# PEER gate matrices: one-hots and gate rows moved from fp32 to bf16, the gate split into three bf16 parts, built per pair of batches

A Trainium2 kernel in raw Bass, reviewed for correctness before it was run.

## The reference

~~~python
import jax
import jax.numpy as jnp
from jax import lax
import numpy as np
D_MODEL = 1024
BATCH = 1
SEQ = 512
DEPTH = 1
D_MIX = D_MODEL
RMS_EPS = 1e-6
MLSTM_HEADS = 4
MLSTM_DQK = 128
MLSTM_DV = 128
MLSTM_CHUNK = 64
MLA_HEADS = 4
MLA_Q_RANK = 256
MLA_KV_RANK = 128
MLA_NOPE = 128
MLA_ROPE = 64
MLA_DV = 128
MLA_DQK = MLA_NOPE + MLA_ROPE
ATTN_Q_BLOCK = 128
ROPE_THETA = 10000.0
PEER_HEADS = 8
PEER_N_KEYS = 128
PEER_N_EXPERTS = PEER_N_KEYS * PEER_N_KEYS
PEER_D_KEY = 256
PEER_TOPK = 16
PEER_TOKEN_BLOCK = 128
IN_SPLITS = (
    MLSTM_HEADS * MLSTM_DQK,
    MLSTM_HEADS * MLSTM_DQK,
    MLSTM_HEADS * MLSTM_DV,
    MLSTM_HEADS * MLSTM_DV,
    MLSTM_HEADS,
    MLSTM_HEADS,
    MLA_Q_RANK,
    MLA_KV_RANK,
    MLA_ROPE,
)
D_IN = sum(IN_SPLITS)
kernel_name = 'hybrid_mlstm_mla_peer_layer'
def rms_norm(x, g):
    xf = x.astype(jnp.float32)
    y = xf * lax.rsqrt(jnp.mean(xf * xf, axis=-1, keepdims=True) + RMS_EPS)
    return (y * g.astype(jnp.float32)).astype(x.dtype)
def mlstm_group(mq, mk, mv, mo, mi, mf, b_i, b_f, norm_g):
    B, S, _ = mq.shape
    H, L = MLSTM_HEADS, MLSTM_CHUNK
    NC = S // L
    f32 = jnp.float32
    def heads(t, d):
        return t.reshape(B, S, H, d).transpose(0, 2, 1, 3).astype(f32)
    q = heads(mq, MLSTM_DQK)
    k = heads(mk, MLSTM_DQK) * (MLSTM_DQK ** -0.5)
    v = heads(mv, MLSTM_DV)
    i_pre = jnp.moveaxis((mi + b_i).astype(f32), -1, 1)
    log_f = jax.nn.log_sigmoid(jnp.moveaxis((mf + b_f).astype(f32), -1, 1))
    def to_chunks(t):
        return jnp.moveaxis(t.reshape(B, H, NC, L, *t.shape[3:]), 2, 0)
    causal = jnp.tril(jnp.ones((L, L), dtype=bool))
    def chunk_step(carry, xs):
        C, n, m = carry
        qc, kc, vc, ic, fc = xs
        b = jnp.cumsum(fc, axis=-1)
        a = b + m[..., None]
        D = b[..., :, None] - b[..., None, :] + ic[..., None, :]
        D = jnp.where(causal, D, -jnp.inf)
        m_t = jnp.maximum(a, jnp.max(D, axis=-1))
        Dw = jnp.exp(D - m_t[..., None])
        aw = jnp.exp(a - m_t)
        s = jnp.einsum('bhtd,bhsd->bhts', qc, kc) * Dw
        num = aw[..., None] * jnp.einsum('bhtd,bhde->bhte', qc, C) + jnp.einsum('bhts,bhse->bhte', s, vc)
        den = aw * jnp.einsum('bhtd,bhd->bht', qc, n) + jnp.sum(s, axis=-1)
        h = num / jnp.maximum(jnp.abs(den), jnp.exp(-m_t))[..., None]
        bL = b[..., -1]
        g = bL[..., None] - b + ic
        m_new = jnp.maximum(bL + m, jnp.max(g, axis=-1))
        decay = jnp.exp(bL + m - m_new)
        w = jnp.exp(g - m_new[..., None])
        C_new = decay[..., None, None] * C + jnp.einsum('bhs,bhsd,bhse->bhde', w, kc, vc)
        n_new = decay[..., None] * n + jnp.einsum('bhs,bhsd->bhd', w, kc)
        return (C_new, n_new, m_new), h
    init = (jnp.zeros((B, H, MLSTM_DQK, MLSTM_DV), f32),
            jnp.zeros((B, H, MLSTM_DQK), f32),
            jnp.zeros((B, H), f32))
    xs = (to_chunks(q), to_chunks(k), to_chunks(v), to_chunks(i_pre), to_chunks(log_f))
    _, h = lax.scan(chunk_step, init, xs)
    h = jnp.moveaxis(h, 0, 2).reshape(B, H, S, MLSTM_DV).transpose(0, 2, 1, 3)
    h = rms_norm(h, norm_g.reshape(H, MLSTM_DV)).reshape(B, S, H * MLSTM_DV)
    return (jax.nn.sigmoid(mo.astype(f32)) * h).astype(mq.dtype)
def apply_rope(t, cos, sin):
    nope, rp = t[..., :MLA_NOPE], t[..., MLA_NOPE:]
    half = MLA_ROPE // 2
    r1, r2 = rp[..., :half], rp[..., half:]
    rot = jnp.concatenate([r1 * cos - r2 * sin, r1 * sin + r2 * cos], axis=-1)
    return jnp.concatenate([nope, rot], axis=-1)
def mla_group(cq, ckv, kr, positions, cq_g, w_uq, ckv_g, w_ukv, q_g, k_g):
    B, S, _ = cq.shape
    H = MLA_HEADS
    f32 = jnp.float32
    q = (rms_norm(cq, cq_g) @ w_uq).reshape(B, S, H, MLA_DQK)
    kv = (rms_norm(ckv, ckv_g) @ w_ukv).reshape(B, S, H, MLA_NOPE + MLA_DV)
    k_nope, v = kv[..., :MLA_NOPE], kv[..., MLA_NOPE:]
    k_rope = jnp.broadcast_to(kr[:, :, None, :], (B, S, H, MLA_ROPE))
    k = jnp.concatenate([k_nope, k_rope], axis=-1)
    q = rms_norm(q, q_g)
    k = rms_norm(k, k_g)
    inv_freq = ROPE_THETA ** (-jnp.arange(0, MLA_ROPE, 2, dtype=f32) / MLA_ROPE)
    ang = positions.astype(f32)[..., None] * inv_freq
    cos = jnp.cos(ang)[:, :, None, :].astype(q.dtype)
    sin = jnp.sin(ang)[:, :, None, :].astype(q.dtype)
    q = apply_rope(q, cos, sin).transpose(0, 2, 1, 3)
    k = apply_rope(k, cos, sin).transpose(0, 2, 1, 3)
    v = v.transpose(0, 2, 1, 3)
    QB = ATTN_Q_BLOCK
    NB = S // QB
    scale = MLA_DQK ** -0.5
    key_pos = jnp.arange(S)
    def attend(args):
        q_blk, bi = args
        sc = jnp.einsum('bhqd,bhkd->bhqk', q_blk, k).astype(f32) * scale
        q_pos = bi * QB + jnp.arange(QB)
        sc = jnp.where(key_pos[None, :] <= q_pos[:, None], sc, -jnp.inf)
        p = jax.nn.softmax(sc, axis=-1).astype(v.dtype)
        return jnp.einsum('bhqk,bhkd->bhqd', p, v)
    q_blocks = jnp.moveaxis(q.reshape(B, H, NB, QB, MLA_DQK), 2, 0)
    o = lax.map(attend, (q_blocks, jnp.arange(NB)))
    o = jnp.moveaxis(o, 0, 2).reshape(B, H, S, MLA_DV).transpose(0, 2, 1, 3)
    return o.reshape(B, S, H * MLA_DV)
def peer(h, w_q, keys_1, keys_2, u_table, v_table):
    B, S, D = h.shape
    T = B * S
    TB = PEER_TOKEN_BLOCK
    K = PEER_TOPK
    half = PEER_D_KEY // 2
    def block(xb):
        qry = (xb @ w_q).reshape(TB, PEER_HEADS, PEER_D_KEY)
        s1 = jnp.einsum('thd,nd->thn', qry[..., :half], keys_1)
        s2 = jnp.einsum('thd,nd->thn', qry[..., half:], keys_2)
        v1, i1 = lax.top_k(s1, K)
        v2, i2 = lax.top_k(s2, K)
        cand = (v1[..., :, None] + v2[..., None, :]).reshape(TB, PEER_HEADS, K * K)
        sc, ci = lax.top_k(cand, K)
        idx = (jnp.take_along_axis(i1, ci // K, axis=-1) * PEER_N_KEYS
               + jnp.take_along_axis(i2, ci % K, axis=-1))
        gate = jax.nn.softmax(sc.astype(jnp.float32), axis=-1)
        act = jax.nn.gelu(jnp.einsum('thed,td->the', u_table[idx], xb).astype(jnp.float32), approximate=False)
        return jnp.einsum('the,thed->td', (gate * act).astype(xb.dtype), v_table[idx])
    y = lax.map(block, h.reshape(T // TB, TB, D))
    return y.reshape(B, S, D).astype(h.dtype)
def setup_inputs(seed: int = 0) -> dict:
    key = jax.random.key(seed)
    ks = jax.random.split(key, 24)
    f32 = jnp.float32
    def normal(k, shape, scale):
        return jax.random.normal(k, shape, f32) * scale
    def gain(k, shape):
        return 1.0 + 0.02 * jax.random.normal(k, shape, f32)
    x = jax.random.normal(ks[0], (BATCH, SEQ, D_MODEL), f32)
    offsets = jax.random.randint(ks[1], (BATCH, 1), 0, 1024, dtype=jnp.int32)
    positions = (offsets + jnp.arange(SEQ, dtype=jnp.int32)[None, :]).astype(jnp.int32)
    return {
        'x': x,
        'positions': positions,
        'attn_norm_g': gain(ks[2], (DEPTH, D_MODEL)),
        'w_in': normal(ks[3], (DEPTH, D_MODEL, D_IN), D_MODEL ** -0.5),
        'b_igate': normal(ks[4], (DEPTH, MLSTM_HEADS), 0.1),
        'b_fgate': jnp.linspace(3.0, 6.0, MLSTM_HEADS, dtype=f32)[None, :] + normal(ks[5], (DEPTH, MLSTM_HEADS), 0.1),
        'mlstm_norm_g': gain(ks[6], (DEPTH, MLSTM_HEADS * MLSTM_DV)),
        'cq_norm_g': gain(ks[7], (DEPTH, MLA_Q_RANK)),
        'w_uq': normal(ks[8], (DEPTH, MLA_Q_RANK, MLA_HEADS * MLA_DQK), MLA_Q_RANK ** -0.5),
        'ckv_norm_g': gain(ks[9], (DEPTH, MLA_KV_RANK)),
        'w_ukv': normal(ks[10], (DEPTH, MLA_KV_RANK, MLA_HEADS * (MLA_NOPE + MLA_DV)), MLA_KV_RANK ** -0.5),
        'q_norm_g': gain(ks[11], (DEPTH, MLA_DQK)),
        'k_norm_g': gain(ks[12], (DEPTH, MLA_DQK)),
        'w_out': normal(ks[13], (DEPTH, D_MIX, D_MODEL), D_MIX ** -0.5),
        'ffn_norm_g': gain(ks[14], (DEPTH, D_MODEL)),
        'peer_w_q': normal(ks[15], (DEPTH, D_MODEL, PEER_HEADS * PEER_D_KEY), D_MODEL ** -0.5),
        'peer_keys_1': normal(ks[16], (DEPTH, PEER_N_KEYS, PEER_D_KEY // 2), (PEER_D_KEY // 2) ** -0.5),
        'peer_keys_2': normal(ks[17], (DEPTH, PEER_N_KEYS, PEER_D_KEY // 2), (PEER_D_KEY // 2) ** -0.5),
        'peer_u': normal(ks[18], (DEPTH, PEER_N_EXPERTS, D_MODEL), D_MODEL ** -0.5),
        'peer_v': normal(ks[19], (DEPTH, PEER_N_EXPERTS, D_MODEL), PEER_HEADS ** -0.5),
    }
def reference(x, positions, attn_norm_g, w_in, b_igate, b_fgate, mlstm_norm_g, cq_norm_g, w_uq,
              ckv_norm_g, w_ukv, q_norm_g, k_norm_g, w_out, ffn_norm_g, peer_w_q, peer_keys_1,
              peer_keys_2, peer_u, peer_v):
    split_idx = [int(s) for s in np.cumsum(IN_SPLITS)[:-1]]
    for l in range(DEPTH):
        h = rms_norm(x, attn_norm_g[l])
        proj = h @ w_in[l]
        mq, mk, mv, mo, mi, mf, cq, ckv, kr = jnp.split(proj, split_idx, axis=-1)
        y_m = mlstm_group(mq, mk, mv, mo, mi, mf, b_igate[l], b_fgate[l], mlstm_norm_g[l])
        y_a = mla_group(cq, ckv, kr, positions, cq_norm_g[l], w_uq[l], ckv_norm_g[l], w_ukv[l],
                        q_norm_g[l], k_norm_g[l])
        mixed = jnp.concatenate([y_m.astype(x.dtype), y_a.astype(x.dtype)], axis=-1)
        x = x + mixed @ w_out[l]
        h = rms_norm(x, ffn_norm_g[l])
        x = x + peer(h, peer_w_q[l], peer_keys_1[l], peer_keys_2[l], peer_u[l], peer_v[l])
    return x
_drawn_inputs = setup_inputs
def setup_inputs(seed=0):
    import zlib
    import numpy as np
    out = dict(_drawn_inputs(seed))
    spreads = {}
    factors = {'b_igate': 64.0,
     'mlstm_norm_g': 26.317,
     'cq_norm_g': 6.922,
     'ckv_norm_g': 5.536,
     'q_norm_g': 6.882,
     'k_norm_g': 6.886,
     'ffn_norm_g': 8.0}
    for name, (base, spread) in spreads.items():
        noise = np.random.default_rng([zlib.crc32(name.encode()), seed]).standard_normal(out[name].shape)
        drawn = base * np.exp(spread * noise) if base else spread * noise
        out[name] = jnp.asarray(drawn.astype(out[name].dtype))
    for name, factor in factors.items():
        out[name] = (out[name] * factor).astype(out[name].dtype)
    return out
~~~

## The kernel before

This version passed the check below.

Parts that the change does not touch are left out, as marked.

~~~python
import itertools
from contextlib import ExitStack
import concourse.bass as bass
import numpy as np
from concourse import mybir
F32 = mybir.dt.float32
F32R = mybir.dt.float32r
I32 = mybir.dt.int32
U32 = mybir.dt.uint32
ALU = mybir.AluOpType
ACT = mybir.ActivationFunctionType
AX_X = mybir.AxisListType.X
P = 128
D = 1024
S = 512
TB = S // P
KD = D // P
H = 4
DH = 128
ROPE = 64
HALF = ROPE // 2
DQK = DH + ROPE
QR, KVR = 256, 128
D_IN = 4 * H * DH + 2 * H + QR + KVR + ROPE
COL_G = 4 * H * DH
NW = D_IN - COL_G
N_Q = 2 * H
N_KV = N_Q + QR
N_KR = N_KV + KVR
UNIT = 2 * DH
UNITS = COL_G // UNIT
EPS = 1e-6
PH = 8
NK = 128
TOPK = 16
NEG = -1e30
LOWEST = -3.0e38
TWO_PI = 2.0 * np.pi
MAGIC = 1.5 * 2.0**23
RUNS = []
# ... lines 41 to 49 left out
CAND = _pos
C_ID, C_IOTA, C_MIN, C_NEG, C_FREQ, C_GQ, C_GK = 0, 128, 256, 384, 512, 544, 736
C_OFF = 928
C_W = 960
PACK = float(2**15)
V_ATT, V_ML, V_CQ, V_CKV, V_BI, V_BF = 0, 8, 12, 14, 15, 16
V_W = 17
E_BLOCKS = NK
GROUP = 4
PAIR = 2 * GROUP
V_RING = 8
GROUPS = E_BLOCKS // GROUP
KEPT = 3
SAVED = E_BLOCKS - KEPT * GROUP
ND = S - P
NE = 32
NA = ND - NE
T1 = P + NE
SLOTS = PH * TOPK
CHUNK = 32
CHUNKS = NA // CHUNK
BATCH = 4
BATCHES = NA // BATCH
PRE_BODY, PRE_TRIPS = 4, 18
MAIN_BODY, MAIN_TRIPS = 8, 6
OH_RING = 4
RING = 4
MAIN_BATCHES = 16
PER_BLOCK = 3 * KD
PER_BATCH = MAIN_BODY * PER_BLOCK // MAIN_BATCHES
BATCHES_IN = [(2 * j, 2 * j + 1) for j in range(MAIN_BODY)]
PRE = PRE_BODY * PRE_TRIPS
POST = PRE + MAIN_BODY * MAIN_TRIPS
POOL_FIRST, SHARE_FROM = 16, 20
Z_BANKS = 2
POST_ADDS = 1
LEAD = 3
assert E_BLOCKS - POST == 2 * RING and PRE_BODY == RING and MAIN_BODY % RING == 0
assert MAIN_BATCHES * MAIN_TRIPS >= BATCHES > MAIN_BATCHES * (MAIN_TRIPS - 1) and MAIN_BATCHES * BATCH == 2 * CHUNK
EXP_TRIP, TRI_TRIP = PRE_TRIPS - 3, PRE_TRIPS - 2
NORM_AT, TAB_AT = 62, 68
SHARED = list(range(SHARE_FROM, POST, 2))
DOTS = [""] * POST + ["aa"] * 4 + [""] * 4
for _n in range(POST):
    if _n + 2 in SHARED:
        DOTS[_n] = "aa"
for _n in [*range(PRE - 25, PRE, 2), *range(PRE + 1, PRE + 32, 2), PRE + 4, PRE + 14, PRE + 24]:
    DOTS[_n] += "b"
for _n in [*range(PRE - 14, PRE, 4), *range(PRE + 32, POST)]:
    DOTS[_n] += "a"
U_DOTS = SLOTS + NE
GATHERS = 2 * U_DOTS
for _n in range(POST + 4, E_BLOCKS):
    DOTS[_n] = "w" * POST_ADDS
ALL_DOTS = "".join(DOTS)
assert ALL_DOTS.count("b") == NE
assert ALL_DOTS.count("a") == SLOTS
ALL_DOTS += "w" * (NE - ALL_DOTS.count("w")) + "v" * SLOTS
ORDER = [(kind, ALL_DOTS[:x].count(kind)) for x, kind in enumerate(ALL_DOTS)]
def dots_before(n):
    return len("".join(DOTS[:n]))
DOTS_PRE = dots_before(PRE)
GELU_TRIP = 4
ADDS_LEFT = GATHERS - dots_before(E_BLOCKS)
ADD_GROUPS = GROUPS - 2
def adds_of(g):
    return g * ADDS_LEFT // ADD_GROUPS - (g - 1) * ADDS_LEFT // ADD_GROUPS if g <= ADD_GROUPS else 0
assert "b" not in "".join(DOTS[PRE + GELU_TRIP * MAIN_BODY:])
PIECE_SIZE = 1800
CHOOSE_SIZES = (400, 2400, 1000, 3100, 1000, 1900, 600, 3350, 3350, 3350, 3350, 200, 400, 700)
Y_BANKS = (4, 5, 6, 7, 2, 3, 0, 1)
LAG_T, LAG_V = 2, 4
# ... lines 122 to 162 left out
JOBS = front_jobs()
INDEX = {name: n for n, (name, _) in enumerate(JOBS)}
ENGINE_OF = dict(JOBS)
NTH = {name: sum(e == eng for _, e in JOBS[: n + 1]) for n, (name, eng) in enumerate(JOBS)}
D_OFF = [0, 512, 896, 1152]
D_ALL = 1280
MID = 11
WO_AT = 5
LAST_OF_UNIT = [(n, h) for n in ("mq", "mk") for h in (1, 3)] + [(n, i, TB - 1) for n in ("mv", "mo") for i in (0, 1)]
def build(nc, a):
    ctx = ExitStack()
    with ctx:
        base = 16512
        def at(name, kb, shape, dt=F32):
            return nc.alloc_sbuf_tensor_at(name, shape, dt, offset=base + int(kb * 1024))
        def sem(name):
            return ctx.enter_context(nc.semaphore(name))
        fence = ctx.enter_context(nc.sbuf_tensor("whole_sbuf", [P, (212800 // 4)], F32))
        ps = ctx.enter_context(nc.psum_tensor("banks", [P, 8, 512], F32))
# ... lines 182 to 236 left out
        mix_lo = at("mix_lo", 81.5, [P, KD, S], F32R)
        w_out = at("w_out", 134, [P, KD, D])
        wo_lo = at("wo_lo", 134, [P, KD, D], F32R)
        wo_hi_a = at("wo_hi_a", 97.5, [P, 5, D], F32R)
        wo_hi_b = at("wo_hi_b", 50, [P, KD - 5, D], F32R)
        wo_hi = [wo_hi_a[:, k, :] if k < 5 else wo_hi_b[:, k - 5, :] for k in range(KD)]
        ffn_gain = at("ffn_gain", 38, [P, D])
        h2_nat = at("h2_nat", 182, [P, 3, D])
        H2_SLOT = (0, 1, 2, 1)
        h2_hi = at("h2_hi", 22, [P, KD, S], F32R)
        h2_lo = at("h2_lo", 166, [P, KD, S], F32R)
        wq_raw = [at(f"wq_raw{i}", kb, [P, KD, UNIT]) for i, kb in enumerate((42, 117.5, 106))]
        wq_hi = [at(f"wq_hi{i}", kb, [P, KD, UNIT], F32R) for i, kb in enumerate((126, 66))]
        wq_lo = [at(f"wq_lo{i}", kb, [P, KD, UNIT], F32R) for i, kb in enumerate((194, 74))]
        qryT = at("qryT", 186, [P, 3, S])
        keysT = at("keysT", 206.25, [P, 2, NK])
        best_v = at("best_v", 86, [P, 2, TB, PH, TOPK])
        best_i = at("best_i", 90, [P, 2, TB, PH, TOPK], U32)
        best_tmp = at("best_tmp", 94, [P, 2, NK])
        u_raw = at("u_raw", 118, [P, 4, KD, P])
        u_hi = at("u_hi", 134, [P, 4, KD, P], F32R)
        u_lo = at("u_lo", 54, [P, 4, KD, P], F32R)
        act_out = at("act_out", 104, [P, RING, NA])
        stage = [at(f"stage{i}", kb, [P, NK, CHUNK]) for i, kb in enumerate((38, 150))]
        oh2 = at("oh2", 70, [P, OH_RING, BATCH, NK])
        gate_rows = at("gate_rows", 78, [P, OH_RING, BATCH, NK])
        cand = at("cand", 70, [P, PH, CAND])
        pay = at("pay", 71.75, [P, PH, CAND])
        picked = at("picked", 73.5, [P, PH // 2, TOPK, CAND])
        pay_f = at("pay_f", 94, [P, 2, PH, TOPK])
        cand_tmp = at("cand_tmp", 95, [P, PH, CAND])
        sc_i = at("sc_i", 97.5, [P, PH, TOPK], U32)
        sc_f = at("sc_f", 98, [P, PH, TOPK])
        e_f = at("e_f", 98.5, [P, PH, TOPK])
        e_i = at("e_i", 99, [P, 3, PH, TOPK], I32)
        tops = at("tops", 100.5, [P, PH])
        sc_v = at("sc_v", 101, [P, TB, PH, TOPK])
        sums = at("sums", 103, [P, TB, PH])
        tri = at("tri", 190.5, [P, TB - 1, 3, SLOTS])
        tab = at("tab", 186, [P, 3, ND])
        opened = at("opened", 103.25, [P, len(SHARED)])
        h2x = at("h2x", 182, [P, D])
        idx1n = at("idx1n", 103.5, [P, SLOTS], I32)
        idx1 = at("idx1", 19.875, [P, NE], I32)
        z1 = at("z1", 203, [P, NE])
        g1 = at("g1", 103.125, [P, NE])
        fold = at("fold", 203.125, [P, NE])
        acc_b = at("acc_b", 182, [P, D])
        idx0 = at("idx0", 20, [P, SLOTS], I32)
        z0 = at("z0", 20.5, [P, SLOTS])
        g0 = at("g0", 21, [P, SLOTS])
        w0 = at("w0", 21.5, [P, SLOTS])
        ROW_KB = {kb: at(f"rows_{kb}", kb, [P, D]) for kb in (110, 114, 195, 199, 38, 42, 46, 50, 162, 118, 122, 126, 130, 34, 177)}
        WIDE, MAIN, POST_KB, LATE = (110, 114, 195, 199, 38, 42, 46, 50), (110, 114, 195, 199), (162, 110, 114), (118, 122, 126, 130, 34, 177)
        U_WIDE = DOTS_PRE // len(WIDE) * len(WIDE)
        POST_TURNS = 3
        U_LATE = U_DOTS + POST_TURNS * len(POST_KB)
        U_SLOT = [WIDE[s % len(WIDE)] if s < U_WIDE else MAIN[s % len(MAIN)] if s < U_DOTS
                  else POST_KB[(s - U_DOTS) % len(POST_KB)] if s < U_LATE
                  else (LATE + POST_KB)[(s - U_LATE) % (len(POST_KB) + len(LATE))] for s in range(len(ORDER))]
        U_ROWS = len(WIDE)
        U_NTH = [U_SLOT[:s].count(U_SLOT[s]) for s in range(len(ORDER))]
        U_BEFORE = [max([x for x in range(s) if U_SLOT[x] == U_SLOT[s]], default=None) for s in range(len(ORDER))]
        V_KB = (38, 42, 46, 50, 62, 66, 54, 58)
# ... lines 301 to 312 left out
        act_d = nc.dram_tensor("act_scratch", [E_BLOCKS, P, NA], F32).ap()
        h2x_d = nc.dram_tensor("h2x_scratch", [NE, D], F32).ap()
        gate_d = nc.dram_tensor("gate_scratch", [NK // PAIR, P, CHUNKS, PAIR, CHUNK], F32).ap()
# ... lines 316 to 425 left out
        def free(ins, job):
            ins.then_inc(freed[ENGINE_OF[job]], 1)
        def gate_bank(b):
            return ps[:, 4 + b % 4, :].rearrange("p (w n) -> p w n", w=BATCH)
        def lo_slot(n):
# ... lines 431 to 451 left out
        def _(sp):
# ... lines 453 to 480 left out
            for h in range(PH):
# ... lines 482 to 488 left out
                if h == 1:
                    sp.wait_ge(h2_ready, 2)
                    sp.dma_start(h2x_d, h2_nat[0:NE, H2_SLOT[1], :]).then_inc(h2x_saved, 16)
            def load_u(n, j):
                sp.dma_start(u_raw[:, j % 4, :, :],
# ... lines 494 to 510 left out
            for i in range(SHARE_FROM // PRE_BODY):
                pre(i)
                if i == 0:
                    sp.wait_ge(h2_placed, 1)
                    sp.wait_ge(h2x_saved, 16)
                    for x in range(P // NE):
                        sp.dma_start(h2x[x * NE:(x + 1) * NE, :], h2x_d).then_inc(h2x_in, 16)
            with sp.Fori(SHARE_FROM // PRE_BODY, PRE_TRIPS) as i:
                pre(i)
            def save_gates(i, chunk):
                sp.wait_ge(gate_staged, i * MAIN_BATCHES + (chunk + 1) * CHUNK // BATCH)
                sp.dma_start(gate_d[:, :, bass.ds(i * 2 + chunk, 1)].rearrange("g p o n t -> p g (o n t)"),
                             stage[chunk][:].rearrange("p (g n) t -> p g (n t)", n=PAIR)).then_inc(gate_saved[chunk], 16)
            def main(i):
                for j in range(MAIN_BODY):
                    n = i * MAIN_BODY + (PRE + j)
                    wait_ulo(sp, i, PRE + j, MAIN_BODY)
                    load_u(n + 4, j)
                    if not isinstance(n, int) or n - 2 < SAVED:
# ... lines 530 to 535 left out
            for y in range(P // NE):
                sp.dma_start(g1[y * NE:(y + 1) * NE, :], tri[0:NE, 0, 0, y * NE:(y + 1) * NE]).then_inc(g1_in, 16)
            main(0)
            with sp.Fori(1, MAIN_TRIPS - 1) as i:
# ... lines 540 to 608 left out
        def _(pool):
            def split_unit(r):
                pool.wait_ge(wihi_ready, r + 1)
                nc.gpsimd.tensor_tensor(wi_lo[:, r % 2, :, :], wi_raw[:, r % 3, :, :],
                                        wi_hi[:, r % 2, :, :].bitcast(F32), ALU.subtract).then_inc(wilo_ready, 1)
            nc.gpsimd.memset(ones_sq[:], 1.0).then_inc(rr_ready, 1)
            def scale_heads(rows, last):
# ... lines 616 to 637 left out
            def split_out(k):
                pool.wait_ge(wohi_ready, k + 1)
                nc.gpsimd.tensor_tensor(wo_lo[:, k, :], w_out[:, k, :], wo_hi[k].bitcast(F32),
                                        ALU.subtract).then_inc(wolo_ready, 1)
            for k in range(KD // 2):
                split_out(k)
# ... lines 644 to 650 left out
            for h in range(PH):
                pool.wait_ge(wqhi_ready, h + 1)
                nc.gpsimd.tensor_tensor(wq_lo[h % 2][:], wq_raw[h % 3][:], wq_hi[h % 2][:].bitcast(F32),
                                        ALU.subtract).then_inc(wqlo_ready, 1)
            def split_u(n):
                pool.wait_ge(uhi_ready, n + 1)
                if n == 3:
                    arrived(pool, ("qry", PH - 1, 1))
                nc.gpsimd.tensor_tensor(u_lo[:, n % 4, :, :], u_raw[:, n % 4, :, :],
                                        u_hi[:, n % 4, :, :].bitcast(F32), ALU.subtract).then_inc(ulo_pool, 1)
            v_flat = a["v"].rearrange("n p d -> (n p) d")
            def gather_u(s):
# ... lines 663 to 665 left out
                if kind == "b" and x == 0:
                    pool.wait_ge(idx1_ready, 1)
                    for y in range(P // NE):
                        nc.gpsimd.dma_start(idx1[y * NE:(y + 1) * NE, :], idx1n[0:NE, y * NE:(y + 1) * NE]
                                            ).then_inc(idx1_in, 16)
                    pool.wait_ge(idx1_in, 16 * (P // NE))
                if s == U_DOTS:
                    pool.wait_ge(gate_saved[1], 16 * (CHUNKS // 2))
# ... lines 674 to 694 left out
        def _(act):
# ... lines 696 to 711 left out
            for k in range(KD):
                act.wait_ge(xT_in[k], 16)
                nc.scalar.activation(hT_hi[:, k, :], xT[:, k, :], ACT.Copy,
                                     scale=vecs[:, V_ATT + k:V_ATT + k + 1]).then_inc(hhi_ready, 1)
            for t in range(TB):
                act.wait_ge(x_in[t], 16)
# ... lines 718 to 733 left out
            act.wait_ge(fabs_ready, 1)
            nc.scalar.activation(g_tmp[:], g_tmp[:], ACT.Exp, scale=-1.0).then_inc(exp_ready, 1)
            act.wait_ge(exp_ready, 1)
            nc.scalar.activation(g_tmp[:], g_tmp[:], ACT.Ln, bias=1.0).then_inc(ln_ready, 1)
            for h in range(2, H):
                arrived(act, ("mq", h))
# ... lines 740 to 742 left out
            act.wait_ge(m_ready, 1)
            nc.scalar.activation(g_f[:], g_f[:], ACT.Exp, scale=-1.0).then_inc(em_ready, 1)
            round_unit(5)
            for t in range(TB):
# ... lines 747 to 826 left out
            for k in range(KD):
                j = ("mT", k)
                arrived(act, j)
                if k < H:
                    nc.scalar.activation(mix_hi[:, k, :], bank(j), ACT.Copy,
                                         scale=vecs[:, V_ML + k:V_ML + k + 1]).then_inc(mixhi_ready, 1)
                else:
                    nc.scalar.activation(mix_hi[:, k, :], bank(j), ACT.Copy).then_inc(mixhi_ready, 1)
# ... lines 835 to 862 left out
            def u_arrived(n, j):
                act.wait_ge(u_in[j], n // 4 * 16 + 16 if isinstance(n, int) else (n - j) * 4 + 16)
            def round_u(n, j, first=False):
                u_arrived(n, j % 4)
# ... lines 867 to 869 left out
            for h in range(PH):
# ... lines 871 to 879 left out
                if h == PH - 2:
                    round_u(0, 0, True)
            for n in range(1, LEAD):
                round_u(n, n, True)
            for j in (2, 3):
                emptied(act, JOBS[(len(JOBS) - 1) // 8 * 8 + j][0])
            nc.scalar.activation(h2_first, h2_nat[:, 0, :], ACT.Copy).then_inc(h2_placed, 1)
            def gelu(n, j, first=False):
                act.wait_ge(z_done, n + 1)
                if isinstance(n, int) and n >= SAVED:
                    nc.scalar.activation(act_kept[:, n - SAVED, :], ps[:, j % Z_BANKS, 0:NA], ACT.Gelu
                                         ).then_inc(act_ready, 1)
                    return
                if not first:
                    act.wait_ge(act_saved[j % RING], (n - j % RING) * (16 // RING))
# ... lines 895 to 898 left out
                    round_u(n + LEAD, j + LEAD, isinstance(n, int) and n + LEAD < RING)
                    gelu(n, j, isinstance(i, int) and i == 0)
                    if j == exp_after:
                        act.wait_ge(gate_pre, TB)
                        nc.scalar.activation(sc_v[:], sc_v[:], ACT.Exp).then_inc(gate_exp, 1)
            trip(0)
            with act.Fori(1, EXP_TRIP) as i:
                trip(i)
            trip(EXP_TRIP, exp_after=1)
            with act.Fori(EXP_TRIP + 1, PRE_TRIPS) as i:
                trip(i)
            round_u(PRE + LEAD, LEAD)
            act.wait_ge(dot_done, U_WIDE)
            def take_gates(i, b, first):
                act.wait_ge(gate_done, i * MAIN_BATCHES + (b + 1))
                if b * BATCH % CHUNK == 0 and not first:
                    act.wait_ge(gate_saved[b * BATCH // CHUNK], i * 16)
                nc.scalar.activation(staged_at(b), gate_bank(b).rearrange("p w n -> p n w"), ACT.Copy).then_inc(gate_staged, 1)
            def token(i, b, w):
                return i * (MAIN_BATCHES * BATCH) + (b * BATCH + w + NE)
            def one_hot(i, b):
                slot, m = b % OH_RING, i * (MAIN_BATCHES // 2) + (b // 2)
                for w in range(BATCH):
                    at_t = tab[:, 2, bass.ds(token(i, b, w), 1)]
                    nc.scalar.activation(oh2[:, slot, w, :], iota, ACT.Square, bias=at_t, scale=-1.0
                                         ).then_inc(oh_square, 1)
                act.wait_ge(oh_square, m * BATCH + BATCH)
                nc.scalar.activation(oh2[:, slot, :, :], oh2[:, slot, :, :], ACT.Relu, bias=1.0, scale=-1.0
                                     ).then_inc(oh_scalar, 1)
            act.wait_ge(tab_ready, 1)
            one_hot(0, 1)
            def main(i, first=False, last=False):
                for j in range(MAIN_BODY):
                    n = i * MAIN_BODY + (PRE + j)
                    if not last or i * MAIN_BATCHES + 2 * j < BATCHES:
                        take_gates(i, 2 * j, first)
                    if not last or i * MAIN_BATCHES + 2 * j + 3 < BATCHES:
                        one_hot(i, 2 * j + 3)
                    round_u(n + LEAD + 1, j + LEAD + 1)
                    gelu(n, j)
                    if not last or i * MAIN_BATCHES + 2 * j + 1 < BATCHES:
                        take_gates(i, 2 * j + 1, first)
                    if isinstance(i, int) and i == GELU_TRIP and j == 2:
                        act.wait_ge(dot_done, dots_before(PRE + GELU_TRIP * MAIN_BODY))
                        nc.scalar.activation(z1[:], z1[:], ACT.Gelu).then_inc(z1_ready, 1)
            main(0, True)
            with act.Fori(1, GELU_TRIP) as i:
                main(i)
            main(GELU_TRIP)
            main(MAIN_TRIPS - 1, last=True)
            def round_v(x, turn):
                act.wait_ge(v_in[x], turn * 16 + 16)
# ... lines 951 to 979 left out
            for c in range(KD):
                act.wait_ge(y_done, c + 1)
                copy(yT[:, c, :], ps[:, Y_BANKS[c], 0:ND]).then_inc(yT_ready, 1)
        @block.vector
        def _(dve):
# ... lines 985 to 998 left out
            def inv_root(sums_ap, n, var, out):
                variance(sums_ap, n, var)
                inverse(var, out)
            def bc(ap, axis, n):
                u = ap.unsqueeze(axis)
                shape = list(u.shape)
# ... lines 1005 to 1008 left out
            for k in range(KD):
                dve.wait_ge(hhi_ready, k + 1)
                nc.vector.scalar_tensor_tensor(
                    out=hT_lo[:, k, :], in0=xT[:, k, :], scalar=vecs[:, V_ATT + k:V_ATT + k + 1],
                    in1=hT_hi[:, k, :].bitcast(F32), op0=ALU.mult, op1=ALU.subtract).then_inc(hlo_ready, 1)
            dve.wait_ge(c_in, 16)
            nc.vector.tensor_copy(c_hi[:], c_raw[:]).then_inc(chi_ready, 1)
            dve.wait_ge(chi_ready, 1)
            nc.vector.tensor_tensor(c_lo[:], c_raw[:], c_hi[:].bitcast(F32), ALU.subtract).then_inc(clo_ready, 1)
            dve.wait_ge(x_sq, TB)
            inv_root(stat[:, 0, 0:TB], D, stat[:, 1, 0:TB], stat[:, 2, 0:TB])
# ... lines 1020 to 1039 left out
            for c0, c1, x in ((N_Q, N_KV, 4), (N_KV, N_KR, 8)):
                v = c_nat[:, :, c0:c1]
                nc.vector.tensor_tensor(v, v, bc(stat[:, 2, x:x + 4], 2, c1 - c0), ALU.mult).then_inc(c_ready, 1)
            dve.wait_ge(ln_ready, 1)
            step(nc.vector.scalar_tensor_tensor(out=g_f[:], in0=g_f[:], scalar=0.0, in1=g_tmp[:],
# ... lines 1045 to 1092 left out
            for t in range(TB):
                for i in range(2):
                    j = ("kv", t, i)
                    arrived(dve, j)
                    free(nc.vector.tensor_copy(kv_nat[:, t, 2 * i:2 * i + 2, :, :],
                                               bank(j).rearrange("p (h w d) -> p h w d", h=2, w=2)), j)
            nc.vector.tensor_copy(k_nat[:, :, :, DH:DQK], bc(c_nat[:, :, N_KR:NW], 2, H)).then_inc(kr_ready, 1)
            dve.wait_ge(qk_sq, 2 * TB * H)
            k_sums = stat[:, 3, 16:32].rearrange("p (t h) -> p t h", h=H)
# ... lines 1102 to 1120 left out
            for x, x_nat in enumerate((q_nat, k_nat)):
# ... lines 1122 to 1128 left out
                settle()
                nc.vector.tensor_tensor(r1, r1, rtmp[:, 0, :, :, :], ALU.subtract).then_inc(qk_ready, 1)
                nc.vector.tensor_tensor(r2, r2, rtmp[:, 1, :, :, :], ALU.add).then_inc(qk_ready, 1)
                dve.wait_ge(qk_ready, 2 * x + 2)
# ... lines 1133 to 1217 left out
            def take_h2(t):
                for i in range(2):
# ... lines 1220 to 1222 left out
                    nc.vector.tensor_tensor(h2_lo[part], bank(j).rearrange("p (k t) -> p k t", k=4),
                                            h2_hi[part].bitcast(F32), ALU.subtract).then_inc(h2lo_ready, 1)
                    dve.wait_ge(h2lo_ready, 2 * t + i + 1)
                    dve.sem_inc(freed["D"], 1)
# ... lines 1227 to 1335 left out
            def split_u(n):
# ... lines 1337 to 1339 left out
                nc.vector.tensor_tensor(u_lo[:, lo_slot(n), :, :], u_raw[:, n % 4, :, :],
                                        u_hi[:, n % 4, :, :].bitcast(F32), ALU.subtract).then_inc(ulo_dve, 1)
            dots = [0]
            def dot():
# ... lines 1344 to 1350 left out
                if kind == "b" and x == 0:
                    dve.wait_ge(h2x_in, 16 * (P // NE))
                if kind in "ab":
                    h2, z = (h2_first, z0) if kind == "a" else (h2x[:], z1)
# ... lines 1355 to 1357 left out
                if x == 0:
                    dve.wait_ge(*((z1_ready, 1) if kind == "w" else (z0_ready, 1)))
                    if kind == "w":
                        dve.wait_ge(g1_in, 16 * (P // NE))
                    z, g = (z1, g1) if kind == "w" else (z0, g0)
                    step(nc.vector.tensor_tensor(z[:], z[:], g[:], ALU.mult))
                    settle()
                dve.wait_ge(dot_done, n)
                if kind == "w" and x == 0:
                    nc.vector.tensor_scalar(acc_b[:], rows[:], z1[:, 0:1], None, ALU.mult).then_inc(dot_done, 1)
                    return
                w, into = (z1, acc_b[:]) if kind == "w" else (z0, x_res[:, 0, :])
                nc.vector.scalar_tensor_tensor(out=into, in0=rows[:], scalar=w[:, x:x + 1], in1=into,
                                               op0=ALU.mult, op1=ALU.add).then_inc(dot_done, 1)
            def normalise():
# ... lines 1373 to 1377 left out
                nc.vector.tensor_tensor(tri[:, :, 0, :].rearrange("p t (h k) -> p t h k", h=PH), sc_v[:, 1:],
                                        bc(sums[:, 1:, :], 3, TOPK), ALU.mult).then_inc(tri_ready, 1)
                step(nc.vector.tensor_tensor(g0[:].rearrange("p (h k) -> p h k", h=PH), sc_v[:, 0],
                                             bc(sums[:, 0, :], 2, TOPK), ALU.mult))
                step(nc.vector.reduce_sum(fold[:], ident.rearrange("p (g t) -> p t g", t=NE), axis=AX_X))
            for _ in choose(0):
                pass
            def splits_and_dots(n):
                if n + 2 in SHARED:
                    nc.vector.memset(opened[:, SHARED.index(n + 2):SHARED.index(n + 2) + 1], 0.0).then_inc(share_open, 1)
                else:
                    split_u(n + 2)
                for _ in DOTS[n]:
                    dot()
            work, done = itertools.chain(*(choose(t) for t in range(1, TB))), 0
            sizes = itertools.cycle(CHOOSE_SIZES)
            for n in range(POOL_FIRST - 2, PRE):
                while done < (n - POOL_FIRST + 3) * PIECE_SIZE:
                    done += next(sizes)
                    next(work, None)
                splits_and_dots(n)
                if n == NORM_AT:
                    normalise()
                if n == TAB_AT:
                    for t in range(TB - 1):
                        dve.wait_ge(triT_done, t + 1)
                        step(nc.vector.tensor_copy(tab[:, :, t * P:(t + 1) * P],
                                                   ps[:, 4 + t, 0:3 * P].rearrange("p (w t) -> p w t", w=3)))
            assert next(work, 0) == 0
            settle()
            dve.sem_inc(tab_ready, 1)
            def one_hots(n):
                slot = n % OH_RING
                if n >= OH_RING:
                    dve.wait_ge(gate_done, n - (OH_RING - 1))
                t0 = n * BATCH + NE
                if n % 2 == 0:
                    nc.vector.tensor_tensor(oh2[:, slot, :, :], bc(iota, 1, BATCH),
                                            bc(tab[:, 2, t0:t0 + BATCH], 2, NK), ALU.is_equal).then_inc(oh_ready, 1)
                for t in range(t0, t0 + BATCH):
                    w = t - t0
                    nc.vector.tensor_scalar(gate_rows[:, slot, w, :], iota, tab[:, 1, t:t + 1], tab[:, 0, t:t + 1],
                                            ALU.is_equal, ALU.mult).then_inc(oh_ready, 1)
            one_hots(0)
            one_hots(1)
            for i in range(MAIN_TRIPS):
                for j in range(MAIN_BODY):
                    splits_and_dots(PRE + i * MAIN_BODY + j)
                    for n in range(2):
                        if i * MAIN_BATCHES + 2 * j + 2 + n < BATCHES:
                            one_hots(i * MAIN_BATCHES + 2 * j + 2 + n)
            def split_v(b):
                dve.wait_ge(vhi_ready, b + 1)
                x = b % V_RING
                nc.vector.tensor_tensor(v_lo[x][:], v_raw[x][:], v_hi[x][:].bitcast(F32), ALU.subtract
                                        ).then_inc(vlo_ready, 1)
            def weights(g):
                if g:
                    dve.wait_ge(wlo_ready, g)
                    m, half = divmod(g - 1, 2)
                    dve.wait_ge(pairs_in[m % 2], m // 2 * 16 + 16)
                    gate = gate_pairs[m % 2][:, :, half * GROUP:(half + 1) * GROUP, :]
                else:
                    dve.wait_ge(gates_in, 16)
                    gate = gates[:]
                if g < KEPT:
                    n0 = SAVED + g * GROUP
                    acts = act_kept[:, g * GROUP:(g + 1) * GROUP, :]
                    dve.wait_ge(act_ready, n0 + GROUP)
                else:
                    acts = act_in[g % 2][:]
                    dve.wait_ge(actg_in[g % 2], ((g - KEPT) // 2) * 16 + 16)
                nc.vector.tensor_tensor(
                    w32[:].rearrange("p n (c t) -> p n c t", t=CHUNK),
                    acts.rearrange("p n (c t) -> p n c t", t=CHUNK),
                    gate.rearrange("p c n t -> p n c t"), ALU.mult).then_inc(w_ready, 1)
            def split_w(g):
                dve.wait_ge(whi_ready, g + 1)
                nc.vector.tensor_tensor(w_lo[g % 2][:], w32[:], w_hi[g % 2][:].bitcast(F32),
                                        ALU.subtract).then_inc(wlo_ready, 1)
            def post_dots(n):
                for _ in DOTS[n]:
# ... lines 1460 to 1505 left out
        def _(pe):
# ... lines 1507 to 1689 left out
            pe.wait_ge(keys_in, 16)
            def queries(h, s, t0=0, t1=TB):
                pe.wait_ge(wqlo_ready, h + 1)
                o = bank(("qry", h, s))[:, t0 * P:t1 * P]
# ... lines 1694 to 1703 left out
            for h in range(PH):
# ... lines 1705 to 1708 left out
                for i in range(2):
                    o = start(("s12", h, i))
                    for tt in range(2):
                        for s in range(2):
                            c0 = (2 * tt + s) * NK
                            t = 2 * i + tt
                            last = mm(o[:, c0:c0 + NK], qryT[:, (2 * h + s) % 3, t * P:(t + 1) * P],
                                      keysT[:, s, :], start=True, stop=True)
                    done(last)
                if h + 1 < PH:
                    start(("qry", h + 1, 1))
                    done(queries(h + 1, 1))
            def first_product(n, j, i, base, body, lo_ring=4, first=False, between=()):
# ... lines 1722 to 1725 left out
                for m in range(PER_BLOCK):
# ... lines 1727 to 1729 left out
                    if m == 2 * KD:
                        wait_ulo(pe, i, base, body)
                    last = mm(o, u[:, q, k, :], h2[:, k, T1:], start=m == 0, stop=m == PER_BLOCK - 1)
                    if m == PER_BLOCK - 1:
                        last.then_inc(z_done, 1)
                    for at_m, make in between:
                        if at_m == m:
                            make()
            assert RING <= INDEX[("s12", PH - 1, 0)] % 8
            for n in range(SHARE_FROM):
                if n < Z_BANKS:
                    emptied(pe, JOBS[(len(JOBS) - 1) // 8 * 8 + n][0])
                first_product(n, n, 0, n, 1, first=n < Z_BANKS)
            with pe.Fori(SHARE_FROM // PRE_BODY, TRI_TRIP) as i:
                for j in range(PRE_BODY):
                    first_product(i * PRE_BODY + j, j, i, j, PRE_BODY)
            for n in range(TRI_TRIP * PRE_BODY, PRE):
                if n == (TRI_TRIP + 1) * PRE_BODY - 2:
                    pe.wait_ge(tri_ready, 2 * (TB - 1) + 1)
                    for t in range(TB - 1):
                        for w in range(3):
                            last = nc.tensor.transpose(ps[:, 4 + t, w * P:(w + 1) * P], tri[:, t, w, :], ident)
                        last.then_inc(triT_done, 1)
                first_product(n, n, 0, n, 1)
            def gate_matrices(i, b, first=False):
                n = i * MAIN_BATCHES + b
                pe.wait_ge(oh_ready, i * (MAIN_BATCHES // 2 * 9) + (b // 2 * 9 + (9 if b % 2 else 5)))
                if b % 2:
                    pe.wait_ge(oh_scalar, i * (MAIN_BATCHES // 2) + (b // 2 + 1))
                if not first:
                    pe.wait_ge(gate_staged, n - 3)
                slot = b % OH_RING
                for w in range(BATCH):
                    last = mm(gate_bank(b)[:, w, :], oh2[:, slot, w, :], gate_rows[:, slot, w, :], start=True, stop=True)
                last.then_inc(gate_done, 1)
            def main(i, first=False, last=False):
                for j in range(MAIN_BODY):
                    between = [((b + 1) * PER_BATCH - 1 - j * PER_BLOCK,
                                lambda b=b: gate_matrices(i, b, first and b < 4))
                               for b in BATCHES_IN[j] if not last or i * MAIN_BATCHES + b < BATCHES]
                    first_product(i * MAIN_BODY + (PRE + j), j, i, PRE + j, MAIN_BODY, between=between)
            main(0, True)
            with pe.Fori(1, MAIN_TRIPS - 1) as i:
                main(i)
            main(MAIN_TRIPS - 1, last=True)
            for n in range(POST, E_BLOCKS):
                first_product(n, n, 0, n, 1, lo_ring=2)
            def turn(half, chunks):
                for c in chunks:
                    pe.wait_ge(yT_ready, max(c + 1, 3 * half + 3))
                    for t in range(3):
                        o = ps[:, Y_BANKS[3 * half + t], c % 4 * P:(c % 4 + 1) * P]
                        end = nc.tensor.transpose(o, yT[:, c, t * P:(t + 1) * P], ident)
                        if c % 4 == 3:
                            end.then_inc(yT_turned, 1)
            def product(b, x, g, q, c, start=False, stop=False):
                ds = slice(c * P, (c + 1) * P)
                y = ps[:, Y_BANKS[c], NE:ND]
                j = x % GROUP
                mm(y, v_hi[x][:, ds], w_hi[q][:, j, :], start=start, stop=False)
                mm(y, v_hi[x][:, ds], w_lo[q][:, j, :], start=False, stop=False)
                return mm(y, v_lo[x][:, ds], w_hi[q][:, j, :], start=False, stop=stop)
            def second(g, q, first=False):
                pe.wait_ge(wlo_ready, g + 1)
# ... lines 1794 to 1803 left out
            def second_last(g, q):
# ... lines 1805 to 1814 left out
                turn(1, (6, 7))
            pe.wait_ge(gate_staged, BATCHES)
            second(0, 0, first=True)
            second(1, 1)
# ... lines 1819 to 1821 left out
            second(GROUPS - 2, 0)
            pe.wait_ge(dot_done, U_DOTS + NE)
            for c in range(KD):
                mm(ps[:, Y_BANKS[c], 0:NE], acc_b[:, c * P:(c + 1) * P], fold[:], start=False, stop=False)
            second_last(GROUPS - 1, 1)
def kernel(x, positions, attn_norm_g, w_in, b_igate, b_fgate, mlstm_norm_g, cq_norm_g, w_uq, ckv_norm_g,
# ... lines 1828 to 1875 left out
    aps = {k: nc.dram_tensor("in_" + k, v.shape, mybir.dt.from_np(v.dtype), kind="ExternalInput").ap()
           for k, v in arrays.items()}
    aps["out"] = nc.dram_tensor("y", (S, D), mybir.dt.float32, kind="ExternalOutput").ap()
# ... lines 1879 to 1882 left out
~~~

## The change

The gate matrices were built from fp32 one-hots and fp32 gate rows, one vector instruction per token. This version keeps the one-hots in bf16, where the values 0, 1 and the key indices are exact, and splits each gate into three bf16 parts whose sum restores the fp32 value. The vector engine now builds a pair of batches with five wide bf16 `tensor_tensor` instructions over token pairs. The PE adds the three parts in PSUM with three bf16 matmuls per token.

~~~diff
--- before.py
+++ after.py
@@ -4,8 +4,9 @@
 import numpy as np
 from concourse import mybir
 F32 = mybir.dt.float32
 F32R = mybir.dt.float32r
+BF16 = mybir.dt.bfloat16
 I32 = mybir.dt.int32
 U32 = mybir.dt.uint32
 ALU = mybir.AluOpType
 ACT = mybir.ActivationFunctionType
@@ -72,8 +73,10 @@
 BATCHES = NA // BATCH
 PRE_BODY, PRE_TRIPS = 4, 18
 MAIN_BODY, MAIN_TRIPS = 8, 6
 OH_RING = 4
+PARTS = 3
+OH_PAIRS = OH_RING // 2
 RING = 4
 MAIN_BATCHES = 16
 PER_BLOCK = 3 * KD
 PER_BATCH = MAIN_BODY * PER_BLOCK // MAIN_BATCHES
@@ -257,10 +260,14 @@
         u_hi = at("u_hi", 134, [P, 4, KD, P], F32R)
         u_lo = at("u_lo", 54, [P, 4, KD, P], F32R)
         act_out = at("act_out", 104, [P, RING, NA])
         stage = [at(f"stage{i}", kb, [P, NK, CHUNK]) for i, kb in enumerate((38, 150))]
-        oh2 = at("oh2", 70, [P, OH_RING, BATCH, NK])
-        gate_rows = at("gate_rows", 78, [P, OH_RING, BATCH, NK])
+        oh2 = at("oh2", 70, [P, OH_RING, BATCH * NK], BF16)
+        oh1 = at("oh1", 74, [P, BATCH, NK, 2], BF16)
+        gate_rows = at("gate_rows", 76, [P, OH_PAIRS, PARTS, BATCH, NK, 2], BF16)
+        left = at("left", 94, [P, ND])
+        iota2 = at("iota2", 97.5, [P, NK, 2], BF16)
+        tab16 = at("tab16", 98, [P, PARTS + 2, ND], BF16)
         cand = at("cand", 70, [P, PH, CAND])
         pay = at("pay", 71.75, [P, PH, CAND])
         picked = at("picked", 73.5, [P, PH // 2, TOPK, CAND])
         pay_f = at("pay_f", 94, [P, 2, PH, TOPK])
@@ -919,12 +926,12 @@
             def one_hot(i, b):
                 slot, m = b % OH_RING, i * (MAIN_BATCHES // 2) + (b // 2)
                 for w in range(BATCH):
                     at_t = tab[:, 2, bass.ds(token(i, b, w), 1)]
-                    nc.scalar.activation(oh2[:, slot, w, :], iota, ACT.Square, bias=at_t, scale=-1.0
+                    nc.scalar.activation(oh2[:, slot, w * NK:(w + 1) * NK], iota, ACT.Square, bias=at_t, scale=-1.0
                                          ).then_inc(oh_square, 1)
                 act.wait_ge(oh_square, m * BATCH + BATCH)
-                nc.scalar.activation(oh2[:, slot, :, :], oh2[:, slot, :, :], ACT.Relu, bias=1.0, scale=-1.0
+                nc.scalar.activation(oh2[:, slot, :], oh2[:, slot, :], ACT.Relu, bias=1.0, scale=-1.0
                                      ).then_inc(oh_scalar, 1)
             act.wait_ge(tab_ready, 1)
             one_hot(0, 1)
             def main(i, first=False, last=False):
@@ -1403,30 +1410,44 @@
                         dve.wait_ge(triT_done, t + 1)
                         step(nc.vector.tensor_copy(tab[:, :, t * P:(t + 1) * P],
                                                    ps[:, 4 + t, 0:3 * P].rearrange("p (w t) -> p w t", w=3)))
             assert next(work, 0) == 0
+            step(nc.vector.tensor_copy(iota2[:], bc(iota, 2, 2)))
+            settle()
+            step(nc.vector.tensor_copy(tab16[:, PARTS:, :], tab[:, 1:, :]))
+            step(nc.vector.tensor_copy(tab16[:, 0, :], tab[:, 0, :]))
+            settle()
+            step(nc.vector.tensor_tensor(left[:], tab[:, 0, :], tab16[:, 0, :], ALU.subtract))
+            settle()
+            step(nc.vector.tensor_copy(tab16[:, 1, :], left[:]))
+            settle()
+            step(nc.vector.tensor_tensor(left[:], left[:], tab16[:, 1, :], ALU.subtract))
+            settle()
+            step(nc.vector.tensor_copy(tab16[:, 2, :], left[:]))
             settle()
             dve.sem_inc(tab_ready, 1)
-            def one_hots(n):
-                slot = n % OH_RING
-                if n >= OH_RING:
-                    dve.wait_ge(gate_done, n - (OH_RING - 1))
-                t0 = n * BATCH + NE
-                if n % 2 == 0:
-                    nc.vector.tensor_tensor(oh2[:, slot, :, :], bc(iota, 1, BATCH),
-                                            bc(tab[:, 2, t0:t0 + BATCH], 2, NK), ALU.is_equal).then_inc(oh_ready, 1)
-                for t in range(t0, t0 + BATCH):
-                    w = t - t0
-                    nc.vector.tensor_scalar(gate_rows[:, slot, w, :], iota, tab[:, 1, t:t + 1], tab[:, 0, t:t + 1],
-                                            ALU.is_equal, ALU.mult).then_inc(oh_ready, 1)
+            def of_tokens(row, t0, n):
+                v = tab16[:, row, t0:t0 + n].rearrange("p (q w) -> p q w", w=2)
+                return bc(v, 2, NK)
+            def one_hots(m):
+                slot, t0 = m % OH_PAIRS, m * 2 * BATCH + NE
+                if m >= OH_PAIRS:
+                    dve.wait_ge(gate_done, 2 * (m - OH_PAIRS) + 2)
+                step(nc.vector.tensor_tensor(oh1[:], bc(iota2[:], 1, BATCH), of_tokens(PARTS, t0, 2 * BATCH),
+                                             ALU.is_equal))
+                even = oh2[:, 2 * slot, :].rearrange("p (q n w) -> p q n w", q=BATCH // 2, w=2)
+                nc.vector.tensor_tensor(even, bc(iota2[:], 1, BATCH // 2), of_tokens(PARTS + 1, t0, BATCH),
+                                        ALU.is_equal).then_inc(oh_ready, 1)
+                settle()
+                for x in range(PARTS):
+                    nc.vector.tensor_tensor(gate_rows[:, slot, x, :, :, :], oh1[:], of_tokens(x, t0, 2 * BATCH),
+                                            ALU.mult).then_inc(oh_ready, 1)
             one_hots(0)
-            one_hots(1)
             for i in range(MAIN_TRIPS):
                 for j in range(MAIN_BODY):
                     splits_and_dots(PRE + i * MAIN_BODY + j)
-                    for n in range(2):
-                        if i * MAIN_BATCHES + 2 * j + 2 + n < BATCHES:
-                            one_hots(i * MAIN_BATCHES + 2 * j + 2 + n)
+                    if i * MAIN_BATCHES + 2 * j + 2 < BATCHES:
+                        one_hots(i * MAIN_BODY + j + 1)
             def split_v(b):
                 dve.wait_ge(vhi_ready, b + 1)
                 x = b % V_RING
                 nc.vector.tensor_tensor(v_lo[x][:], v_raw[x][:], v_hi[x][:].bitcast(F32), ALU.subtract
@@ -1752,16 +1773,23 @@
                         last.then_inc(triT_done, 1)
                 first_product(n, n, 0, n, 1)
             def gate_matrices(i, b, first=False):
                 n = i * MAIN_BATCHES + b
-                pe.wait_ge(oh_ready, i * (MAIN_BATCHES // 2 * 9) + (b // 2 * 9 + (9 if b % 2 else 5)))
+                pe.wait_ge(oh_ready, i * (MAIN_BATCHES // 2 * (PARTS + 1)) + (b // 2 + 1) * (PARTS + 1))
                 if b % 2:
                     pe.wait_ge(oh_scalar, i * (MAIN_BATCHES // 2) + (b // 2 + 1))
                 if not first:
                     pe.wait_ge(gate_staged, n - 3)
                 slot = b % OH_RING
                 for w in range(BATCH):
-                    last = mm(gate_bank(b)[:, w, :], oh2[:, slot, w, :], gate_rows[:, slot, w, :], start=True, stop=True)
+                    if b % 2:
+                        chosen = oh2[:, slot, w * NK:(w + 1) * NK]
+                    else:
+                        chosen = oh2[:, slot, :].rearrange("p (q n w) -> p q n w", q=BATCH // 2, w=2)[:, w // 2, :, w % 2]
+                    q = (b % 2 * BATCH + w) // 2
+                    for x in range(PARTS):
+                        last = mm(gate_bank(b)[:, w, :], chosen, gate_rows[:, slot // 2, x, q, :, w % 2],
+                                  start=x == 0, stop=x == PARTS - 1)
                 last.then_inc(gate_done, 1)
             def main(i, first=False, last=False):
                 for j in range(MAIN_BODY):
                     between = [((b + 1) * PER_BATCH - 1 - j * PER_BLOCK,
~~~

## The check

The check is the build for the chip, then a run in the instruction-level simulator with its race detector on. The run must end, and the outputs must be finite and agree with the reference within bounds. The ways it can end:

A. it passes
B. a data race: two accesses to the same memory (SBUF, PSUM or DRAM) that nothing orders, a PSUM bank conflict among them
C. a semaphore race: a wait that different increments can meet, or an increment or clear that is not ordered with a wait and can change what the wait sees
D. deadlock or hang: instructions wait on each other for ever, whether the build finds the cycle, the simulator stops, or the run times out
E. NaN or inf turns up in an output or on the way
F. wrong values: finite, but they differ from the reference by more than the check allows
G. a read of memory that was never written or still holds another tile's data, or an access out of bounds
H. the build refuses the kernel: no space, an operand or instruction that the hardware rules do not allow, or a check of the builder such as low-precision accumulation
I. the chip stops the program with an error

## The review, before the run

**Memory.**
- `oh2` takes 4·512·2 B = 4 KB (70–74) and `oh1` 2 KB (74–76).
- `gate_rows` takes 2·3·4·128·2·2 B = 12 KB (76–88). It now runs 2 KB into `best_v`.
- `left` is 94–95.5, `iota2` 97.5–98 and `tab16` 98–101.75. Among others, they lie over `pay_f`, `cand_tmp`, `sc_i`, `sc_f`, `e_f`, `e_i`, `tops` and part of `sc_v`.
- These are scratch of `choose` and `normalise`. `assert next(work, 0) == 0` comes first, and `normalise` ran at block 62.
- The `settle()` after the `iota2` copy orders the last `sc_v` reads before `tab16`.
- The placement of `act_kept` is not shown. ACT first writes it at block 116, after `take_gates` has waited for all 88 batches, so even an overlap would be ordered.

**Table set-up.** The `settle()` after the `iota2` copy also covers the `tab` copies. Every later read of `left` or `tab16` follows a `settle()`, and `tab_ready` is raised after the last one. ACT's first write to `oh2` waits on `tab_ready`.

**`oh_ready`.** Each pair adds 1 (`even`) + 3 (`gate_rows`) = 4. The PE waits for `i*32 + (b//2+1)*4`, which is 4(m+1) for pair m on every trip. The end is 44·4 = 176, and only the vector engine increments.

**Slot reuse.** Pair m writes `gate_rows[m%2]` and `oh2[2*(m%2)]` after `gate_done >= 2*(m-2)+2`, when both batches of pair m−2 are consumed. ACT owns the odd `oh2` slots. Its `one_hot(i, 2j+3)` follows `take_gates(i, 2j)`, which is past the old batch 2j−1.

**Deadlock.** Pair k needs batches up to 2k−3, which end in block PRE+k−2. The PE first needs pair k in block PRE+k. The guard 2k−2 equals the old one for the odd batch. The loop reaches m = 43, the last pair of 88 batches.

**Indices.**
- A pair starts at `t0 = 8m+32`, and the last one ends at 384 = ND.
- The PE reads `q = (b%2*4+w)//2` and parity `w%2`, matching the "(q w)" order of `of_tokens`.
- Even slots are read as (q n w), as `even` writes them. Odd slots are contiguous, as ACT writes them.
- All vector operands have three free dimensions, as in code that already passed.

**PSUM.** Each token's group runs start, middle, stop before the next token starts. The Trainium skill's page "PSUM — Partial Sum Buffer" says a starting matmul clears the bank's bits but not its data, so finished tokens keep their values. Banks 4–7 stay apart from the z banks, and `gate_staged >= n-3` still guards bank reuse.

**Numerics.** Indices up to 127 and the one-hots are exact in bf16. Three bf16 parts cover the fp32 mantissa, products with 1.0 are exact, and PSUM adds in fp32. ACT's squares stay 0 at a match and at least 1 elsewhere after rounding, so the Relu gives exact 1 and 0.

**Least trusted place: `oh1`.** It has one buffer.
- Pair m's write follows pair m−1's three reads on the same engine. Those reads raise `oh_ready`, not the step counter.
- No wait covers them: pair 1 has no `gate_done` wait, and later waits reach only pair m−2.
- Program order alone separates read and later write. `weights` does guard a like reuse of `w32` with `wait_ge(wlo_ready, g)`, so a strict detector could object.
- The skill's page "VectorE: DVE Perf Modes" reports stale data for a read after a write. This is the opposite direction on a strict FIFO: earlier reads come before later writes. The read after write within a pair is settled. That makes the reuse more likely acceptable than not.

Chances: A 54%, B 30%, C 1%, D 2%, E 1%, F 4%, G 3%, H 4%, I 1%.

Forecast: A

## The result

The version failed with a data race.

~~~text
RaceCondition: Single-core race (core 0)
WRITE(oh1_128) without proper synchronization with prior op READ(oh1_128) which is DVE instruction #1072, but this WRITE is only synchronized with DVE instructions through #1068.
Prior Instruction I-5754 : DVE TensorTensor out=[dt.bfloat16@gate_rows_129_set+2048:[[6144, 128], [1, 1024]]] in=[dt.bfloat16@oh1_128_set:[[1024, 128], [1, 1024]], dt.bfloat16@tab16_132_set+800:[[1920, 128], [2, 4], [0, 128], [1, 2]]] op=AluOpType.mult  update:S[oh_ready]++1
Current Instruction I-5760 : DVE TensorTensor out=[dt.bfloat16@oh1_128_set:[[1024, 128], [1, 1024]]] in=[dt.bfloat16@iota2_131_set:[[256, 128], [0, 4], [1, 256]], dt.bfloat16@tab16_132_set+1192:[[1920, 128], [2, 4], [0, 128], [1, 2]]] op=AluOpType.is_equal  update:S[dve_step]++1
~~~

## The repair

A later version passed the same check. Against the failing version:

~~~diff
--- before.py
+++ after.py
@@ -1426,18 +1426,20 @@
             settle()
             dve.sem_inc(tab_ready, 1)
             def of_tokens(row, t0, n):
                 v = tab16[:, row, t0:t0 + n].rearrange("p (q w) -> p q w", w=2)
                 return bc(v, 2, NK)
             def one_hots(m):
                 slot, t0 = m % OH_PAIRS, m * 2 * BATCH + NE
                 if m >= OH_PAIRS:
                     dve.wait_ge(gate_done, 2 * (m - OH_PAIRS) + 2)
+                if m:
+                    dve.wait_ge(oh_ready, m * (PARTS + 1))
                 step(nc.vector.tensor_tensor(oh1[:], bc(iota2[:], 1, BATCH), of_tokens(PARTS, t0, 2 * BATCH),
                                              ALU.is_equal))
                 even = oh2[:, 2 * slot, :].rearrange("p (q n w) -> p q n w", q=BATCH // 2, w=2)
                 nc.vector.tensor_tensor(even, bc(iota2[:], 1, BATCH // 2), of_tokens(PARTS + 1, t0, BATCH),
                                         ALU.is_equal).then_inc(oh_ready, 1)
                 settle()
                 for x in range(PARTS):
                     nc.vector.tensor_tensor(gate_rows[:, slot, x, :, :, :], oh1[:], of_tokens(x, t0, 2 * BATCH),
                                             ALU.mult).then_inc(oh_ready, 1)
~~~

## Why

The fault is in `one_hots(m)`. `oh1` is one buffer, allocated as `[P, BATCH, NK, 2]` with no slot index. Each pair writes it once and then reads it three times, all on the vector engine. The write is `step(nc.vector.tensor_tensor(oh1[:], ...))`. The reads are the three `gate_rows` products, and they raise `oh_ready`, not the step counter: `ALU.mult).then_inc(oh_ready, 1)`.

The tool's offsets identify both instructions.
- The prior one writes `gate_rows` at element 2048. A part takes 4·128·2 = 1024 elements and a slot takes 3072, so this is slot 0, x = 2.
- Its `tab16` offset is 800 = 2·384 + 32: row 2, t0 = 32. It is the last product of pair 0.
- The current one reads `tab16` at 1192 = 3·384 + 40: row `PARTS`, t0 = 40. It is pair 1's write of `oh1`.

No visible wait stands between them that covers the read.
- The `settle()` in pair 0 follows `even`. It covers the write of `oh1` but stands before the three products.
- Pair 1 skips the `gate_done` wait, because `m >= OH_PAIRS` is false for m = 1.
- Between the two calls runs `splits_and_dots(PRE)`, and none of its waits reached the products.

The tool's numbers fit this. If only computing instructions are numbered, #1068 is pair 0's `oh1` write, #1069 is `even`, and #1070 to #1072 are the three products. The write is therefore known to follow #1068 and no more. That numbering is inferred.

In the printed code later pairs have the same hole. For m ≥ 2 the wait is `gate_done` ≥ 2(m−2)+2. It implies that the PE saw `oh_ready` ≥ 4(m−1), which covers pairs up to m−2 only. Pair m−1's products are not covered by it. The run stopped at pair 1, so whether a wait in the left-out lines happens to help a later pair is not shown.

The version before had no such buffer. The one-hots and gate rows that the vector engine built went straight to the PE, and `gate_done` guarded their reuse. The change added an intermediate that is both written and read by the vector engine, and for its reuse kept only the guard meant for the PE.

The repair is two lines: `if m:` and `dve.wait_ge(oh_ready, m * (PARTS + 1))`. Each pair adds 1 + 3 = 4 to `oh_ready`, and only this engine adds. Before pair m the total is exactly 4m, so the wait can be met only when the last product of pair m−1 has completed. It cannot deadlock, since all 4m increments come from instructions ahead of it on the same queue. It orders the accesses on completion, so it is a cure and not a way to hide the report.

The repair diff touches nothing else. The bf16 split of the gate, the index layout, the three PSUM matmuls per token and the PE's `oh_ready` arithmetic stayed as they were and passed with it.

## On a chip

Probably only the checker objects, but nothing shown settles it. The Trainium skill's page "VectorE: DVE Perf Modes" measures stale data for a read right after a write on this engine, and it reports that one intervening vector instruction removes it; it measures no overwrite after a read. Here the queue is in order and `splits_and_dots` puts at least a memset or a `split_u` between the read and the next write.

## The review in hindsight

The review found the exact place and the exact gap: "Those reads raise `oh_ready`, not the step counter" and "pair 1 has no `gate_done` wait, and later waits reach only pair m−2". It then forecast A, with B at 30%.

The step that went wrong is "That makes the reuse more likely acceptable than not." It assumed that the detector takes program order on one engine as enough for a write after a read. The only support was a hardware argument about a strict FIFO, but the check runs a race detector, and the question there is whether a wait covers the read.

The code held evidence on this before any run, and the review had quoted it. `weights` waits on `wlo_ready` before it rewrites `w32`. `wlo_ready` is raised by `split_w`, on the same vector engine, when it has read `w32`. That wait orders a vector write after a vector read and does for `w32` what `oh1` lacked. It should have outweighed the FIFO argument.

The rest of the review held: the repaired version passed with the counts, indices, PSUM use and numerics that it found safe.

## What to carry to other kernels

When a change adds a scratch buffer that one engine both writes and reads, look for two waits: one from the write to the read, and one from the last read to the next write. This detector does not take program order on the vector engine as the second. See which semaphore the last reader raises and whether any wait before the next write covers that read, starting with the early trips on which a ring guard is skipped. A guard tied to a consumer on another engine that lags by a ring depth of two or more does not by itself protect a buffer with a single slot.
